# A change to a kernel

A Trainium2 kernel in raw Bass. Each change is traced through the code before it is run; then its result is given, and at the end why.

## The inputs

From the reference program:

~~~python
D_MODEL = 1024
BATCH = 1
SEQ = 256
DEPTH = 2
MLA_HEADS = 8
QK_NOPE = 64
QK_ROPE = 32
V_HEAD = 64
Q_LORA = 256
KV_LORA = 256
ROPE_THETA = 10000.0
ATTN_BLOCK = 128
SC_GROUPS = 8
SC_WIDTH = 512
SC_K = 3
CF_GROUPS = 8
CF_WIDTH = 512
CF_K = 31
GM_GROUPS = 4
GM_WIDTH = 512
GM_CHUNK = 128
N_BRANCH = 4
FFN_HIDDEN = -(-8 * D_MODEL // (3 * 256)) * 256
N_IN = Q_LORA + KV_LORA + QK_ROPE + 3 * SC_WIDTH + 2 * CF_WIDTH + 2 * GM_WIDTH + N_BRANCH * D_MODEL
EPS = 1e-6
CHUNK = 64
N_MEM = 256
NORM_EPS = 1e-6
NEG_INF = -1e30
RWKV_HEADS = 8
RWKV_HEAD_DIM = 64
RWKV_DIM = RWKV_HEADS * RWKV_HEAD_DIM
RWKV_DECAY_RANK = 64
RWKV_A_RANK = 64
RWKV_V_RANK = 32
RWKV_GATE_RANK = 128
RWKV_LNX_EPS = 1e-5 * RWKV_HEAD_DIM
RWKV_SIZES = (RWKV_DIM, RWKV_DIM, RWKV_DIM, RWKV_DECAY_RANK, RWKV_A_RANK, RWKV_GATE_RANK)
RWKV_COLS = sum(RWKV_SIZES)
DSA_HEADS = 8
DSA_HEAD_DIM = 64
DSA_DIM = DSA_HEADS * DSA_HEAD_DIM
IDX_HEADS = 8
IDX_DIM = 64
DSA_TOPK_MAX = 256
Q_BLOCK = 128
def setup_inputs(seed=0):
    out = dict(first_inputs(seed))
    for name, value in second_inputs(seed + 1).items():
        if name != "x":
            out[name + "_2"] = value
    return out
def setup_inputs(seed=0):
    import zlib
    import numpy as np
    out = dict(_drawn_inputs(seed))
    spreads = {}
    factors = {'mla_q_norm': 7.928,
     'mla_kv_norm': 5.704,
     'cf_conv_b': 2.674,
     'cf_ln_b': 4.345,
     'gm_ln_b': 3.812,
     'gm_bs': 5.0,
     'gate_b': 4.464,
     'norm_mix_2': 5.937,
     'rwkv_w2_2': 25.582,
     'rwkv_a0_2': 8.0,
     'rwkv_v0_2': 3.642,
     'rwkv_kk_2': 64.0,
     'rwkv_ka_2': 8.0,
     'rwkv_lnx_g_2': 64.0,
     'rwkv_lnx_b_2': 64.0,
     'dsa_q_norm_2': 55.007,
     'dsa_k_norm_2': 58.519,
     'idx_k_norm_2': 50.946,
     'norm_mem_2': 34.821,
     'mem_tok_norm_2': 31.7,
     'mem_q_norm_2': 33.262,
     'mem_k_norm_2': 33.202,
     'norm_ffn_2': 37.293,
     'moe_bias_2': 58.528,
     'rwkv_w0_2': 3.644}
    for name, (base, spread) in spreads.items():
        noise = np.random.default_rng([zlib.crc32(name.encode()), seed]).standard_normal(out[name].shape)
        drawn = base * np.exp(spread * noise) if base else spread * noise
        out[name] = jnp.asarray(drawn.astype(out[name].dtype))
    for name, factor in factors.items():
        out[name] = (out[name] * factor).astype(out[name].dtype)
    return out
~~~

## The kernel

This version passes the check below. Parts that the changes do not touch are left out, as marked.

~~~python
import numpy as np
from contextlib import ExitStack
import concourse.bass as bass
from concourse import mybir
S = 256
F32 = mybir.dt.float32
F32R = mybir.dt.float32r
I32 = mybir.dt.int32
U32 = mybir.dt.uint32
ALU = mybir.AluOpType
ACT = mybir.ActivationFunctionType
AXX = mybir.AxisListType.X
MUL, ADD, SUB, MAX, MIN = ALU.mult, ALU.add, ALU.subtract, ALU.max, ALU.min
# ... lines 14 to 37 left out
class Ring:
    def __init__(self, views):
        self.views, self.now, self.i = views, [None] * len(views), 0
    def take(self):
        n = len(self.views)
        i = next(j % n for j in range(self.i, self.i + n) if self.now[j % n] is None or self.now[j % n].out != "held")
# ... lines 44 to 49 left out
    def next(self, name, inc=1):
        if name not in self.sem:
            self.sem[name] = self.ctx.enter_context(self.nc.semaphore(name))
            self.count[name] = 0
        self.count[name] += inc
        return self.sem[name], self.count[name]
# ... lines 56 to 58 left out
    def wait_ge(self, *signals):
        for sem, value in flat(signals):
            if self.seen.get(sem.name, 0) < value:
                self.e.wait_ge(sem, value)
                self.seen[sem.name] = value
    def tick(self, ins):
        ins.then_inc(self.own)
        self.n += 1
        return self.own, self.n
def flat(signals):
    r = []
    for s in signals:
        if isinstance(s, list):
            r += flat(s)
        elif s is not None:
# ... lines 74 to 121 left out
C2 = float(np.float32(np.round((TWO_PI - C1) * 2**20) / 2**20))
C3 = float(TWO_PI - C1 - C2)
MAGIC = 12582912.0
CDE = float(np.exp(-0.5) / 2)
GELU = float(np.sqrt(2 / np.pi))
def build(nc, ctx, ins, out):
    P = Signals(nc, ctx)
# ... lines 129 to 144 left out
    RS = sb("RS", 4 * 48)
# ... lines 146 to 177 left out
    def big(off, *shape, dt=F32):
        n = int(np.prod(shape))
        assert off + n <= ARENA, (off, shape)
        placed[0] += 1
        v = nc.alloc_sbuf_tensor_at(f"b{placed[0]}_{off}", [128, n], dt, offset=arena_at + 4 * off)[:, :]
        if len(shape) == 1:
            return v
        if len(shape) == 2:
            return v.rearrange("p (a b) -> p a b", b=shape[1])
        if len(shape) == 3:
            return v.rearrange("p (a b c) -> p a b c", b=shape[1], c=shape[2])
        return v.rearrange("p (a b c d) -> p a b c d", b=shape[1], c=shape[2], d=shape[3])
    def big2(off, *shape):
        n = int(np.prod(shape))
        return [big(off, *shape, dt=F32R), big(off + n, *shape, dt=F32R)]
    def bc(ap, n):
        return ap.unsqueeze(1).broadcast_to([ap.shape[0], n, ap.shape[-1]])
# ... lines 195 to 197 left out
        st = Step(kind)
# ... lines 199 to 202 left out
        b.ps = b.v
# ... lines 204 to 234 left out
    def unit_of(src, m, n, rows=None):
        u = Step("unit")
        u.i = len(units)
        u.src, u.m, u.n, u.rows = src, m, n, rows
# ... lines 239 to 241 left out
        u.raw = P.next(f"w_raw{f}" if rows is None else f"w_rows{f}", 16)
# ... lines 243 to 260 left out
    def gemm(kind, banks, kt, rhs, rdy, fields, ending=False):
        wide = SLOT // (kt * 128) if kt <= 4 else 1
        for n, blocks in enumerate(banks):
# ... lines 264 to 269 left out
            for t, (arr, b) in enumerate(blocks):
                for k0, k1 in chunks(kt):
                    b0 = b - b % wide
                    key = (id(arr), b0, k0)
                    if held is None or held[0] != key:
# ... lines 275 to 284 left out
    def split(dst, src, rdy, fac=1.0):
        st = step("split")
        st.dst, st.src, st.rdy, st.fac = dst, src, rdy, fac
        st.hi, st.lo = P.next("sp_hi"), P.next("sp_lo")
# ... lines 289 to 291 left out
        o.src, o.nt, o.bk, o.wait, o.end = src, nt, a_bank(full=False), [], None
# ... lines 293 to 301 left out
        st = step("square")
        st.sc, st.src, st.t0, st.rdy = Scr.take(), o.src[:, t0:t0 + 2, :], t0, rdy
        st.done = P.next("square")
        o.wait.append(st)
        sums_pe(o, keep)
    def mean_rs(src, nt, scale, eps, rdy, final=1.0, o=None):
        if o is None:
# ... lines 309 to 315 left out
        st = mean(o, scale, eps, final)
        yield
        return spread(st)
    def mean(o, scale, eps, final=1.0):
        st = step("mean")
        st.o, st.scale, st.eps, st.final, st.sc = o, scale, eps, final, Scr.take()
        emptied(o.bk)
        st.rs = P.next("rs")
        return st
    def spread(mn):
        st = step("spread")
        st.bk, st.sc, st.rdy = a_bank(), mn.sc, mn.rs
        mn.sc.out = st.bk.full
        return st.bk
    def head_rs(kind, src, nt, scale, eps, rdy, fields, heads=2, floor=None):
        w = heads
        bk = a_bank(full=False)
# ... lines 333 to 339 left out
        hr = step("hrs")
        hr.bk, hr.sums, hr.sc, hr.n = bk, st.done, Scr.take(), nt * 2 * w
        hr.scale, hr.eps, hr.floor = scale, eps, floor
        emptied(bk)
        hr.rs = P.next("rs")
        yield
        done = []
        for t0 in range(0, nt, 2):
            st = step(kind)
            st.m, st.t0, st.w, st.bk, st.sc, st.rdy, st.src = min(2, nt - t0), t0, w, a_bank(), hr.sc, hr.rs, src
            fields(st)
            done.append(emptied(st.bk))
        hr.sc.out = st.bk.full
        return done
    def rmsnorm(src, nt, gkey, l, dst, rdy, war=None, o=None):
        bk = yield from mean_rs(src, nt, 1.0 / (128 * nt), 1e-6, rdy, o=o)
# ... lines 356 to 370 left out
    def next_head():
        stage_no[0] += 1
        if stage_no[0] < len(HEADS):
            off = HEADS[stage_no[0]][2]
            xg[0] = h2 if off is None else big2(off, 8, S)
# ... lines 376 to 380 left out
        st = step("x_parts")
        st.p, st.gains, st.rdy = p, [vec(key, l, 2 * p + u) for u in range(2)], x_ready[p]
        st.dst = [d[:, 2 * p:2 * p + 2, :] for d in xg[0]]
        st.hi, st.lo = [P.next("xp_hi") for _ in range(2)], [P.next("xp_lo") for _ in range(2)]
# ... lines 385 to 387 left out
    def x_low(xp):
        if xp is not None:
# ... lines 390 to 394 left out
    class Wide:
# ... lines 396 to 411 left out
        def take_out(self, fields, raw):
            then = []
            for n, (b, us, pieces) in enumerate(self.jobs):
# ... lines 415 to 417 left out
                if raw is not None:
# ... lines 419 to 421 left out
            while then:
                then = [g for g in [f() for f in then if f is not None] if g is not None]
    def raw_fields(st, raw):
        st.rsb = raw.rsb
# ... lines 426 to 428 left out
    def start(kind, banks, fields, parts):
# ... lines 430 to 441 left out
        raw.rhs, raw.rdy = kcols(xg[0]), dict(xg_rdy)
# ... lines 443 to 447 left out
        mn = mean(x_sums[0], 1.0 / 1024, 1e-6)
        w.part(parts[-1], 8)
        bk = spread(mn)
        st = step("rsb")
        st.bk, st.war = bk, list(rsb_read)
# ... lines 453 to 470 left out
    def normed_x(raw):
        toks, before = {}, None
# ... lines 473 to 475 left out
        for t in range(0, 8, 2):
# ... lines 477 to 481 left out
            if before is not None:
# ... lines 483 to 488 left out
    def residual_rms(m, rdy, fac, o):
        sums_pe(o)
        mn = mean(o, fac * fac / 1024, 1e-6, fac)
        bk = spread(mn)
# ... lines 493 to 516 left out
    def ld(queue, slot, dst, src, rdy=None):
        st = step("load")
        st.dst, st.src, st.rdy, st.queue = dst, src, rdy, queue
        st.done = P.next("ld_" + slot, 16)
        return st.done
    def take_up(dst, src, war=None):
# ... lines 523 to 525 left out
    def attention(nh, q, kk, scale, v, dst, dv, rdy, nks=(256, 256), pen=None):
        kept, turned, done = {}, {}, []
        for h in range(nh + 2):
            if h < nh:
                st = step("scores" if pen is None else "scores_pen")
                st.q, st.kk, st.nks, st.scale, st.rdy, st.pen = q(h), kk(h), nks, scale, rdy, pen
                st.bk, st.sc, st.st, st.su = a_bank(), Scr.take(), Stat.take(), Stat.take()
                st.p3 = pair(st.sc.v)
                if pen is None:
# ... lines 535 to 572 left out
        first.sc, first.sc2 = Scr.take(), Scr.take()
        first.pos, first.freq, first.ld = pos.partition_broadcast(128), freq, P.next("ld_pos", 16)
        done = []
# ... lines 576 to 587 left out
    def block1_mix(l):
# ... lines 589 to 607 left out
        zero = step("zeros")
# ... lines 609 to 735 left out
                    q_turn(qr.pop(0))
                yield
            st = step("values1")
            st.bks = [bank(Gb) for _ in range(2)]
            st.rhs, st.rdy, st.V, st.pieces = kcols([x[:, 2:4, :] for x in CP2]), ck, V, []
            for g in range(2):
                u = unit(w_ukv, 4 * g, 4, 0, 2)
                st.pieces.append([piece(u, 0, tb, 0, 2) for tb in range(2)])
            st.split_to = u.i + 1 + AHEAD
            for tb in range(2):
                st.bks[tb].full, st.bks[tb].at = st.pieces[1][tb].mark, st.bks[tb].i
                vd.append(emptied(st.bks[tb]))
            yield
        def rest():
            cd2 = []
            def to_cc(n, st):
                st.dst, st.src, st.war = ZS[:, 2 * n:2 * n + 2, 1:257], pair(st.bk.ps[:, :]), zero.zs
                cd2.append(emptied(st.bk))
            def to_x(n, st):
                st.z, st.c = ZS[:, 2 * n:2 * n + 2, 1:257], cd2[n]
                cd2[n] = emptied(st.bk)
            yield from paced(gemm("copy", pairs(wb, 4, 4), 8, rhs, hall, to_cc), W1R)
            yield from paced(gemm("times", pairs(wb, 8, 4), 8, rhs, hall, to_x), W1R)
            sd = []
            for t in range(4):
                st = step("short")
                st.t, st.l, st.sc, st.ZS, st.B, st.rdy, st.b = t, l, Scr.take(), ZS, Bc, list(cd2), list(bd)
                st.y = P.next("short_y")
                st.done = st.sc.out = P.next("short")
                sd.append(st.done)
            yield
            ud, vd = [], []
            def to_u(n, st):
                gelu_fields(st, 512, row(GU[:, 2 * n:2 * n + 2, :]), st.bk.ps[:, :])
                ud.append(st.done)
            yield from paced(gemm("gelu", pairs(wb, 20, 4), 8, rhs, hall, to_u), W1R)
            st = step("values2")
            st.bks = [bank(Gb) for _ in range(2)]
            st.rhs, st.rdy, st.pieces = rhs, hall, []
            st.k0s = range(0, 8, 2)
            for g in range(4):
                u = unit(ins["w_gv"][l], g, 1, 0, 8)
                st.pieces.append([piece(u, 0, tb, 0, 8) for tb in range(2)])
            st.split_to = u.i + 1 + AHEAD
            for tb in range(2):
                st.bks[tb].full, st.bks[tb].at = st.pieces[3][tb].mark, st.bks[tb].i
            vals = st
            for tb in range(2):
                st = step("gm_norm")
# ... lines 785 to 791 stand in the diff
            yield GW
            gd = []
            for g in range(4):
                st = step("gm_mix")
                st.g, st.bk, st.GV, st.WS, st.GR, st.GU, st.rdy, st.ws, st.gr, st.sc = g, a_bank(), GV, WS, GR, GU, vd, t_ws, t_gr, Scr.take()
                emptied(st.bk)
                st.u = ud
                st.done = st.sc.out = P.next("gm_mix")
                gd.append(st.done)
            yield
            late["s"] = split(BcS, Bc, sd)
            yield
            late["g"] = split(GUS, GU, gd)
            yield
        def gating():
            hb = step("half_bias")
            hb.sc, hb.l = Scr.take(), l
            hb.done = P.next("half_bias")
            gates = []
            yield from gemm("glu", pairs(wb, 16, 4), 8, rhs, hall, to_g)
            def to_gate(n, st):
                st.dst, st.hb, st.b = G[:, n:n + 1, :], hb.sc.v[:, n:n + 1], hb.done
                gates.append(emptied(st.bk))
            yield from gemm("gate1", [[(wb, b)] for b in range(28, 60)], 8, rhs, hall, to_gate)
            hb.sc.out = gates[-1]
            late["gates"] = gates
        weave([main(), rest(), conv()], WT1, gating(), FILL1)
        M = big(11264, 8, S)
        M2 = big2(13312, 8, S)
        mt = {}
        for b, (src, key, W) in enumerate(((BcS, "s", "w_o_sc"), (GUS, "g", "w_o_gm"), (CYS, "y", "w_o_cf"), (CP2, "o", "w_o_mla"))):
            gb = {"s": 1, "g": 3, "y": 2, "o": 0}[key]
            def to_m(n, st, b=b, gb=gb):
                st.b, st.M, st.G = b, row(M[:, 2 * n:2 * n + 2, :]), row(G[:, 8 * gb + 2 * n:8 * gb + 2 * n + 2, :])
                st.gates = [late["gates"], late["od"]]
                emptied(st.bk)
                if b == 0:
                    mt[n] = st.bk.out
                    return
                st.sc, st.m = Scr.take(), mt[n]
                st.done = st.sc.out = mt[n] = P.next("merge")
                if b == 3:
                    mt[n] = split([x[:, 2 * n:2 * n + 2, :] for x in M2], M[:, 2 * n:2 * n + 2, :], st.done)
            yield from gemm("merge", pairs(ins[W][l], 0, 8), 4, kcols(src), late[key], to_m)
        Y = big(0, 8, S)
        yd, ys = [], sums(Y, 8)
        gread = list(mt.values())
        yield from gemm_late("y_out", pairs(ins["w_out"][l], 0, 8), kcols(M2), {k: mt[k // 2] for k in range(8)}, y_out(Y, "npo", l, gread, ys, yd))
        residual_rms(Y, yd, 0.5, ys)
    def first_up(Wg, Wu, nt, F2, parts, side=None, read=None):
        fd, late = {}, []
        def to_f(j0):
            def f(n, st):
# ... lines 845 to 847 left out
                if read is not None:
# ... lines 849 to 860 left out
        beside = side(raw) if side is not None else iter(())
# ... lines 862 to 870 left out
    def ffn_up(Wg, Wu, nt, F2, hd, war, gate=None, rdy=None, j0=0):
        fd = {}
        def to_f(n, st):
# ... lines 874 to 877 left out
            if gate is not None:
# ... lines 879 to 902 left out
    after = []
# ... lines 904 to 916 left out
    def block2_mix(l):
# ... lines 918 to 920 left out
        CS = big(0, 15, S)
        CP = big(12032, 15, 257)
        zero = step("zero2")
        zero.CP, zero.rdy = CP, list(x_ready)
        zero.done = P.next("zero")
        md = []
        def mixed(st, t0, m, pp, srcs):
            st.CP, st.CS, st.t0, st.m, st.pp, st.srcs, st.l, st.zero = CP, CS, t0, m, pp, srcs, l, zero.done
# ... lines 929 to 1001 left out
        def rwkv():
# ... lines 1003 to 1028 left out
            kn = yield from head_rs("kk_norm", KK, 4, 1.0, 0.0, [st.done], kk_fields, floor=1e-24)
# ... lines 1030 to 1257 left out
        mt, done = {}, {}
# ... lines 1259 to 1286 left out
        def memory():
# ... lines 1288 to 1296 left out
            for t in range(0, 8, 2):
# ... lines 1298 to 1300 left out
                if first is not None:
# ... lines 1302 to 1310 left out
            yield from paced(gemm("copy", pairs(ins["mem_wkv_2"][l], 0, 4), 8, kcols(MH), dict(mh), to_k), W2K)
# ... lines 1312 to 1325 left out
        before = stage_end[0]
# ... lines 1327 to 1348 left out
        st = step("values3_out")
        st.bks, st.V, st.war = vals.bks, V, before
# ... lines 1351 to 1362 left out
    def block2_moe():
# ... lines 1364 to 1381 left out
        IDF, IDI = big(31344, 3, 35), big(31456, 3, 35, dt=I32)
# ... lines 1383 to 1475 left out
        def rows_unit(t, i, name, at, n):
            if t.rows is None:
# ... lines 1478 to 1590 left out
    def pe_program(e):
        E = Engine(e, own["pe"])
# ... lines 1593 to 1598 left out
        def turn(o, l):
            return e.transpose(o, l, IDENT[0:l.shape[0], 0:l.shape[0]])
        def gemm_step(st):
            E.wait_ge(st.bk.free)
            byk = isinstance(st.rdy, dict)
# ... lines 1604 to 1614 left out
        def wide(st):
            E.wait_ge(st.bk.free)
            for p in st.pieces:
                E.wait_ge(p.u.hi)
                E.wait_ge(p.u.lo)
                for k in range(st.k0, st.k1):
                    E.wait_ge(st.rdy[k])
                    c = slice(k * 128, (k + 1) * 128)
                    r = product(st.bk.ps[:, p.t * S:(p.t + 1) * S], (p.u.whi[:, c], p.u.wlo[:, c]), st.rhs(k), k + p.t == 0, k == 7 and p is st.pieces[-1])
# ... lines 1624 to 1987 left out
        table = dict(xt_turn=xt_turn, ranks=ranks, pick=pick, gather=gather, tile_gate=tile_up, tile_value=tile_up, tile_turn=tile_turn,
# ... lines 1989 to 1994 left out
        for st in steps:
            if st.kind in table:
                table[st.kind](st)
    def act_program(e):
        E = Engine(e, own["act"])
        made = [0]
        def high_parts(upto):
            for u in units[made[0]:upto]:
                E.wait_ge(u.raw)
                if u.split_after is not None:
# ... lines 2005 to 2007 left out
        def load(st):
# ... lines 2009 to 2011 left out
        def split_step(st):
            E.wait_ge(st.rdy)
            e.activation(st.dst[0], st.src, ACT.Copy, scale=st.fac).then_inc(st.hi[0])
# ... lines 2015 to 2018 left out
        def x_parts(st):
            E.wait_ge(st.rdy, t_vec)
            for u in range(2):
                e.activation(st.dst[0][:, u, :], x3[:, 2 * st.p + u, :], ACT.Copy, scale=st.gains[u]).then_inc(st.hi[u][0])
# ... lines 2023 to 2029 left out
        def y_out(st):
# ... lines 2031 to 2034 left out
            for u in range(2):
                ins = e.activation(st.dst[:, u, :], st.bk.ps[:, u * S:(u + 1) * S], ACT.Copy, scale=st.gains[u])
            ins.then_inc(st.bk.out[0])
        def up_gate(st):
            s = st.sc.v
            E.wait_ge(st.gp)
            e.activation(s[:, S:2 * S], s[:, 0:S], ACT.Tanh, scale=0.5).then_inc(st.th[0])
# ... lines 2042 to 2049 left out
        def glu(st):
            E.wait_ge(st.sc.free)
            E.wait_ge(st.bk.full)
            e.activation(st.sc.v, st.bk.ps[:, :], ACT.Tanh, scale=0.5).then_inc(st.bk.out[0])
# ... lines 2054 to 2065 left out
        def scores(st):
            E.wait_ge(st.max)
            E.wait_ge(st.sc.free, st.su.free)
            for b in range(2):
                ins = e.activation(st.p3[:, b, :], pair(st.bk.ps[:, :])[:, b, :], ACT.Exp, bias=st.st.v[:, 2 + b:3 + b],
                                   scale=float(st.scale), accum_out=st.su.v[:, b:b + 1])
# ... lines 2072 to 2088 left out
        def conv_z(st):
            E.wait_ge(st.sc.free)
            E.wait_ge(st.z)
            e.activation(pair(st.sc.v), st.CY[:, 2 * st.p:2 * st.p + 2, :], ACT.Tanh, scale=0.5).then_inc(st.th[0])
        def gelu(st):
# ... lines 2094 to 2098 left out
            e.activation(s, s, ACT.Tanh, scale=GELU).then_inc(st.th[0])
        def gate1(st):
            E.wait_ge(st.b)
            E.wait_ge(st.bk.full)
            e.activation(st.dst[:, 0, :], st.bk.ps[:, 0:S], ACT.Tanh, bias=st.hb, scale=0.5).then_inc(st.bk.out[0])
        def gate2(st):
            E.wait_ge(st.bk.full)
            e.activation(st.dst, st.bk.ps[:, 0:S], ACT.Tanh, scale=0.5).then_inc(st.bk.out[0])
        def up(st):
            E.wait_ge(st.sc.free)
            E.wait_ge(st.bk.full)
            e.activation(st.sc.v[:, 0:S], st.bk.ps[:, 0:S], ACT.Tanh, scale=0.5).then_inc(st.th[0])
        def rope_load(st):
            E.wait_ge(st.sc.free)
            e.dma_start(st.sc.v[:, 0:S].bitcast(I32), st.pos).then_inc(st.ld[0], 16)
# ... lines 2114 to 2122 left out
        def rw_low(st):
# ... lines 2124 to 2126 left out
            e.activation(st.tw.v[:, S:2 * S], st.CS[:, 14, :], ACT.Tanh, scale=0.5).then_inc(st.g0[0])
        def decay(st):
            hb, p = st.lo.hb.v, st.p
            for b, dst, o in ((st.bks[0], st.LW, 0), (st.bks[1], st.AA, 4)):
                E.wait_ge(st.lo.hbd, st.rdy)
                E.wait_ge(b.full)
                for u in range(2):
                    t = 2 * p + u
                    ins = e.activation(dst[:, t, :], b.ps[:, u * S:(u + 1) * S], ACT.Tanh, bias=hb[:, o + t:o + t + 1], scale=0.5)
# ... lines 2136 to 2142 left out
        def v_mix(st):
# ... lines 2144 to 2146 left out
            for u in range(2):
                t = 2 * st.p + u
                ins = e.activation(st.sc.v[:, u * S:(u + 1) * S], st.bk.ps[:, u * S:(u + 1) * S], ACT.Tanh, bias=st.hb.hb.v[:, 8 + t:9 + t], scale=0.5)
# ... lines 2150 to 2160 left out
        def rw_receptance(st):
            pr = st.pr
            E.wait_ge(pr.a2)
            e.activation(pr.LW[:, :, :], pr.CUM[:, :, :], ACT.Exp, scale=-1.0).then_inc(pr.e3x[0])
# ... lines 2165 to 2213 left out
        def index(st):
            s3 = st.sc.v[:, 0:2 * st.nk].rearrange("p (e s) -> p e s", e=2)
            E.wait_ge(st.sc.free)
            for h, b in enumerate(st.bks):
                E.wait_ge(b.full)
                e.activation(s3[:, h, :], b.ps[:, 0:st.nk], ACT.Relu, scale=0.125).then_inc(b.out[0])
# ... lines 2220 to 2233 left out
        def pick(st):
            E.wait_ge(st.war)
            E.wait_ge(st.bk.full)
            e.activation(st.t.SELT, st.bk.ps[:, 0:S], ACT.Copy)
            e.activation(st.t.GC, st.bk.ps[:, S:S + 1], ACT.Copy, scale=0.5).then_inc(st.bk.out[0])
        def gather(st):
            if st.z == 0:
                E.wait_ge(st.war)
                E.wait_ge(st.bk.full)
                e.activation(row(st.t.XG[0][:, 4 * st.c:4 * st.c + 4, :]), st.bk.ps[:, :], ACT.Copy).then_inc(st.bk.out[0])
        def tile_gate(st):
            E.wait_ge(st.sc.free)
            E.wait_ge(st.bk.full)
            e.activation(st.sc.v[:, 0:st.w], st.bk.ps[:, 0:st.w], ACT.Tanh, scale=0.5).then_inc(st.th[0])
        def tile_turn(st):
            E.wait_ge(st.war)
            E.wait_ge(st.bk.full)
            e.activation(row(st.FT[0]), st.bk.ps[:, 0:128 * st.n], ACT.Copy).then_inc(st.hi[0])
        def tile_down(st):
            E.wait_ge(st.war)
            for c, b in enumerate(st.bks):
                E.wait_ge(b.full)
                e.activation(st.DD[0][:, c * 512:(c + 1) * 512], b.ps[:, :], ACT.Copy).then_inc(st.hi[c][0])
        table = dict(xt_turn=xt_turn, pick=pick, gather=gather, tile_gate=tile_gate, tile_turn=tile_turn, tile_down=tile_down,
                     load=load, split=split_step, square=square, x_parts=x_parts, rsb=rsb, v_first=v_first, y_out=y_out, y_out_w=y_out, up_gate=up_gate, up_gate_w=up_gate, hsums=hsums, copy=copy, glu=glu, q=q, values1=values1, values3_out=values3_out,
                     scores=scores, scores_pen=scores_pen, att_turn=att_turn, conv_z=conv_z, gelu=gelu, gm_norm=gelu, gate1=gate1,
                     gate2=gate2, up=up, rope_load=rope_load, rope_table=rope_table, shift=shift, rw_low=rw_low, decay=decay, v_low=v_low, v_mix=v_mix,
                     rw_decay=rw_decay, rw_new_key=rw_new_key, rw_receptance=rw_receptance, rw_keys=rw_keys, g_turn=g_turn, g_w=g_w,
                     g_double=g_double, g_merge_z=g_merge_z, g_solve=g_solve, g_out=g_out, g_state=g_state, keys2=keys2, keys2_turn=keys2_turn,
                     index=index, route=route, gate_row=gate_row)
        for st in steps:
            if st.kind in HAS_UNITS:
                high_parts(st.split_to)
            if st.kind in table:
                table[st.kind](st)
    def dve_program(e):
        E = Engine(e, own["dve"])
        made = [0]
        rs_end = [None]
        def low_parts(upto):
            for u in units[made[0]:upto]:
                E.wait_ge(u.hi)
                if u.split_after is not None:
                    E.wait_ge(u.split_after.free)
                e.tensor_tensor(u.wlo, u.buf, u.whi.bitcast(F32), SUB).then_inc(u.lo[0])
            made[0] = max(made[0], min(upto, len(units)))
        def tt(o, a, b, op):
            return e.tensor_tensor(o, a, b, op)
        def ts(o, a, s1, s2, op0, op1=None):
            if s2 is None:
                return e.tensor_scalar(o, a, s1, None, op0)
# ... lines 2285 to 2318 stand in the diff
            if st.fac == 1.0:
                tt(st.dst[1], st.src, st.dst[0].bitcast(F32), SUB).then_inc(st.lo[0])
            else:
                stt(st.dst[1], st.src, st.fac, st.dst[0].bitcast(F32), MUL, SUB).then_inc(st.lo[0])
        def mean(st):
# ... lines 2324 to 2334 stand in the diff
            E.wait_ge(st.bk.full)
            E.wait_ge(st.sc.free)
            for u in range(2):
                ins = stt(s3[:, u, :], st.src[:, st.t + u, :], st.gains[u], st.bk.ps[:, 0:S], MUL, MUL)
            ins.then_inc(st.done[0])
        def x_low(st):
            xp = st.xp
            for u in range(2):
                E.wait_ge(xp.hi[u])
                stt(xp.dst[1][:, u, :], x3[:, 2 * xp.p + u, :], xp.gains[u], xp.dst[0][:, u, :].bitcast(F32), MUL, SUB).then_inc(xp.lo[u][0])
        def scaled_rsb(st):
            s3 = pair(st.sc.v)
            E.wait_ge(st.rdy, t_vec)
            E.wait_ge(st.sc.free)
            for u in range(2):
                ins = stt(s3[:, u, :], x3[:, st.t + u, :], st.gains[u], RSB[:, :], MUL, MUL)
            ins.then_inc(st.done[0])
        def copy_rs(st):
            E.wait_ge(st.rsb, st.war)
            E.wait_ge(st.bk.full)
            tt(st.dst, pair(st.bk.ps[:, :]), bc(RSB[:, :], 2), MUL).then_inc(st.bk.out[0])
        def shift_rs(st):
            E.wait_ge(st.rsb, st.zero)
            E.wait_ge(st.bk.full)
            for i, (dst, src) in enumerate(st.srcs):
                r = RSB[64 * i:64 * i + st.pp, :]
                ins = tt(dst, src, bc(r, 2) if len(src.shape) == 3 else r, MUL)
            ins.then_inc(st.bk.out[0])
            shift(st)
        def up_gate(st):
            E.wait_ge(st.rsb, st.sc.free)
            E.wait_ge(st.bk.full)
            tt(st.sc.v[:, 0:S], st.bk.ps[:, 0:S], RSB[:, :], MUL).then_inc(st.gp[0])
        def up_rs(st):
            st = st.a
            s, ps = st.sc.v, st.bk.ps
            E.wait_ge(st.gp, st.th)
            E.wait_ge(E.tick(stt(s[:, S:2 * S], s[:, S:2 * S], 1.0, s[:, 0:S], ADD, MUL)))
            stt(s[:, 0:S], ps[:, S:2 * S], 0.5, s[:, S:2 * S], MUL, MUL).then_inc(st.bk.out[0])
            E.wait_ge(st.bk.out)
            tt(s[:, 0:S], s[:, 0:S], RSB[:, :], MUL).then_inc(st.done[0])
        def residual(st):
            E.wait_ge(st.rdy, st.sc.free)
            E.wait_ge(st.bk.full)
            tt(pair(st.sc.v), st.m, bc(st.bk.ps[:, 0:S], 2), MUL).then_inc(st.scaled[0])
            E.wait_ge(st.scaled)
            x = x3[:, 2 * st.p:2 * st.p + 2, :]
            tt(x, x, pair(st.sc.v), ADD).then_inc(st.done[0])
        def kr_rope(st):
# ... lines 2384 to 2396 left out
        def conv(st):
# ... lines 2398 to 2400 left out
            for t in range(4):
# ... lines 2402 to 2405 left out
                ins = stt(CY[:, t, :], CA[:, t, k:k + S], vec("cfw", l, 4 * k + t), CY[:, t, :], MUL, ADD)
# ... lines 2407 to 2418 left out
        def conv_z(st):
            p, CY = st.p, st.CY
            E.wait_ge(st.bk.full)
            for t in (2 * p, 2 * p + 1):
                ins = stt(CY[:, t, :], CY[:, t, :], vec("clg", st.l, t), st.bk.ps[:, 0:S], MUL, MUL)
# ... lines 2424 to 2432 left out
        def conv_y(st):
            z = st.a.CY[:, 2 * st.a.p:2 * st.a.p + 2, :]
            E.wait_ge(st.a.z, st.a.th)
            stt(z, pair(st.a.sc.v), 1.0, z, ADD, MUL).then_inc(st.done[0])
# ... lines 2437 to 2445 left out
        def scores(st):
# ... lines 2447 to 2450 left out
            ts(s[:, 2:4], s[:, 0:2], -float(st.scale), None, MUL).then_inc(st.max[0])
# ... lines 2452 to 2456 left out
        def scores_pen(st):
            s, su, p3, nks = st.st.v, st.su.v, st.p3, st.nks
            E.wait_ge(st.rdy, st.sc.free)
            E.wait_ge(st.bk.full)
            a = [None, None]
            for b in range(2):
                ins = stt(p3[:, b, 0:nks[b]], pair(st.bk.ps[:, :])[:, b, 0:nks[b]], float(st.scale), st.pen(b), MUL, ADD)
                if b:
                    ins.then_inc(st.bk.out[0])
                    a[b] = st.bk.out
                else:
                    a[b] = E.tick(ins)
            E.wait_ge(st.st.free)
            for b in range(2):
                E.wait_ge(a[b])
                m = E.tick(e.reduce_max(s[:, b:b + 1], p3[:, b, 0:nks[b]], AXX))
            E.wait_ge(m)
            ts(s[:, 2:4], s[:, 0:2], -1.0, None, MUL).then_inc(st.max[0])
            E.wait_ge(st.exp)
            E.wait_ge(E.tick(e.reciprocal(su[:, 2:4], su[:, 0:2])))
            for b in range(2):
                ins = ts(p3[:, b, 0:nks[b]], p3[:, b, 0:nks[b]], su[:, 2 + b:3 + b], None, MUL)
            ins.then_inc(st.p[0])
        def att_out(st):
            E.wait_ge(st.bk.full)
            e.tensor_copy(st.dst, st.bk.ps[0:st.dv, 0:S]).then_inc(st.bk.out[0])
        def times(st):
            E.wait_ge(st.c)
            E.wait_ge(st.bk.full)
            tt(st.z, pair(st.bk.ps[:, :]), st.z, MUL).then_inc(st.bk.out[0])
        def short(st):
            y, t, l = st.sc.v[:, 0:S], st.t, st.l
            E.wait_ge(st.sc.free)
            E.wait_ge(st.rdy)
            E.wait_ge(E.tick(ts(y, st.ZS[:, t, 0:S], vec("scw", l, t), None, MUL)))
            E.wait_ge(E.tick(stt(y, st.ZS[:, t, 1:257], vec("scw", l, 4 + t), y, MUL, ADD)))
            stt(y, st.ZS[:, t, 2:258], vec("scw", l, 8 + t), y, MUL, ADD).then_inc(st.y[0])
            E.wait_ge(st.y, st.b)
            tt(st.B[:, t, :], st.B[:, t, :], y, MUL).then_inc(st.done[0])
        def gelu(st):
            s = st.sc.v[:, 0:st.w]
            E.wait_ge(st.sq)
            E.wait_ge(E.tick(ts(s, s, 0.044715, 1.0, MUL, ADD)))
            tt(s, s, st.src, MUL).then_inc(st.in_[0])
            E.wait_ge(st.th)
            stt(st.dst, s, 1.0, st.src, ADD, MUL).then_inc(st.bk.out[0])
        def gm_norm(st):
            gelu(st)
            gv, s, a, b = st.GV, st.sc2.v, st.s1.v, st.s2.v
            E.wait_ge(st.done)
# ... lines 2507 to 2513 stand in the diff
            tt(gv, gv, st.GR[:, 512:1024], ADD).then_inc(st.norm[0])
        def gm_mix(st):
            E.wait_ge(st.sc.free, st.gr)
            E.wait_ge(st.bk.full)
            o = 1024 + st.g * 128
            tt(st.sc.v[:, 0:S].rearrange("p (n t) -> p n t", n=2), st.bk.ps[:, 0:S].rearrange("p (n t) -> p n t", n=2),
               bc(st.GR[:, o:o + 128], 2), ADD).then_inc(st.bk.out[0])
            E.wait_ge(st.bk.out, st.u)
            stt(st.GU[:, st.g, :], st.GU[:, st.g, :], 0.5, st.sc.v[:, 0:S], MUL, MUL).then_inc(st.done[0])
        def half_bias(st):
            E.wait_ge(st.sc.free, t_vec)
            ts(st.sc.v[:, 0:32], vec("gb", st.l, 0, 32), 0.5, None, MUL).then_inc(st.done[0])
        def merge(st):
            E.wait_ge(st.gates)
            if st.b == 0:
                E.wait_ge(st.bk.full)
                stt(st.M, st.G, 1.0, st.bk.ps[:, :], ADD, MUL).then_inc(st.bk.out[0])
                return
            E.wait_ge(st.sc.free)
            E.wait_ge(st.bk.full)
            stt(st.sc.v, st.G, 1.0, st.bk.ps[:, :], ADD, MUL).then_inc(st.bk.out[0])
            E.wait_ge(st.bk.out, st.m)
            tt(st.M, st.M, st.sc.v, ADD).then_inc(st.done[0])
        def up(st):
            s, ps = st.sc.v, st.bk.ps
            E.wait_ge(st.th)
            E.wait_ge(E.tick(stt(s[:, S:2 * S], s[:, 0:S], 1.0, ps[:, 0:S], ADD, MUL)))
            stt(s[:, 0:S], ps[:, S:2 * S], 0.5, s[:, S:2 * S], MUL, MUL).then_inc(st.bk.out[0])
            if st.gate is not None:
                E.wait_ge(st.bk.out, st.g)
                tt(s[:, 0:S], s[:, 0:S], st.gate, MUL).then_inc(st.gated[0])
        def add_x_step(st):
            E.wait_ge(st.before)
            E.wait_ge(st.bk.full)
            if st.fac == 1.0 and st.plain:
                tt(st.x, st.bk.ps[:, :], st.x, ADD).then_inc(st.bk.out[0])
            else:
                stt(st.x, st.bk.ps[:, :], st.fac, st.x, MUL, ADD).then_inc(st.bk.out[0])
        def add_x0(st):
            E.wait_ge(st.gb, st.sc.free)
            E.wait_ge(st.bk.full)
            tt(pair(st.sc.v), pair(st.bk.ps[:, :]), bc(st.gate, 2), MUL).then_inc(st.bk.out[0])
            E.wait_ge(st.bk.out, st.before)
            tt(st.x, st.sc.v, st.x, ADD).then_inc(st.done[0])
        def rope_table(st):
            ang, kx, o = st.a.sc.v[:, 256:512], st.a.sc2.v[:, 0:S], st.o
            shift_, add = ((0.25, np.pi / 2), (0.0, 0.0))[st.j]
            if st.j == 0:
                E.wait_ge(st.a.sc2.free, t_vec)
                E.wait_ge(st.a.ld)
                E.wait_ge(E.tick(ts(ang, st.a.sc.v[:, 0:S].bitcast(I32), st.a.freq, None, MUL)))
            E.wait_ge(E.tick(ts(kx, ang, float(1 / TWO_PI), float(shift_), MUL, ADD)))
            E.wait_ge(E.tick(ts(kx, kx, MAGIC, None, ADD)))
            E.wait_ge(E.tick(ts(kx, kx, -MAGIC, None, ADD)))
            E.wait_ge(E.tick(stt(o, kx, -C1, ang, MUL, ADD)))
            E.wait_ge(E.tick(stt(o, kx, -C2, o, MUL, ADD)))
            E.wait_ge(E.tick(stt(o, kx, -C3, o, MUL, ADD)))
            E.wait_ge(E.tick(ts(o, o, float(add), None, ADD)))
            ts(o, o, 3.1415925, -3.1415925, MIN, MAX).then_inc(st.ang[0])
        def shift(st):
            CP, CS, t0, m, pp = st.CP, st.CS, st.t0, st.m, st.pp
            E.wait_ge(st.bk.out)
            E.wait_ge(st.zero)
            a = E.tick(tt(CS[0:pp, t0:t0 + m, :], CP[0:pp, t0:t0 + m, 0:S], CP[0:pp, t0:t0 + m, 1:257], SUB))
            E.wait_ge(a)
            for t in range(t0, t0 + m):
                ins = stt(CS[0:pp, t, :], CS[0:pp, t, :], vec("mu", st.l, t)[0:pp, :], CP[0:pp, t, 1:257], MUL, ADD)
# ... lines 2581 to 2624 left out
        def gain_norm(st):
            E.wait_ge(st.bk.full)
            ps3 = pair(st.bk.ps[:, 0:st.m * S])
            for u in range(st.m):
                ins = stt(st.src[:, st.t0 + u, :], st.src[:, st.t0 + u, :], st.gains[u], ps3[:, u, :], MUL, MUL)
# ... lines 2630 to 2633 left out
        def rw_decay(st):
# ... lines 2635 to 2641 left out
            stt(pr.AR[:, :, :, 0, :], pr.KK[:, :, :].rearrange(by128, s=128), -1.0, pr.LW[:, :, :].rearrange(by128, s=128), MUL, MUL).then_inc(pr.a1[0])
# ... lines 2643 to 2662 left out
        def rw_keys_end(st):
# ... lines 2664 to 2668 left out
            for t in range(4):
                ins = stt(pr.BB[:, t, :], pr.r3[:, t, :], vec("rk", pr.l, t), pr.k3[:, t, :], MUL, MUL)
# ... lines 2671 to 2677 left out
        def heads(ps, n=8):
# ... lines 2679 to 2741 left out
        def y_center(st):
            yp = row(st.Y[:, 2 * st.p:2 * st.p + 2, :])
            E.wait_ge(st.bk.full)
            stt(yp, st.bk.ps[:, :], -1.0 / 64, yp, MUL, ADD).then_inc(st.bk.out[0])
        def y_gate(st):
            E.wait_ge(st.rdy, t_vec)
            for t in range(4):
                stt(st.Y[:, t, :], st.Y[:, t, :], vec("lxg", st.l, t), st.BB[:, t, :], MUL, ADD).then_inc(st.aff[t][0])
            for t in range(4):
                E.wait_ge(st.aff[t])
                ins = stt(st.Y[:, t, :], st.Y[:, t, :], vec("lxb", st.l, t), st.GG[:, t, :], ADD, MUL)
# ... lines 2753 to 2760 left out
        def index(st):
# ... lines 2762 to 2764 left out
            for h in range(2):
# ... lines 2766 to 2770 left out
                else:
                    E.wait_ge((E.own, E.n))
                    ins = stt(sco, s3[:, h, :], w, sco, MUL, ADD)
# ... lines 2774 to 2778 left out
        def index_mask(st):
            sco = st.SCO[:, st.b0:st.b0 + st.nk]
            E.wait_ge(E.tick(ts(sco, sco, float(8 ** -0.5), None, MUL)))
# ... lines 2782 to 2843 left out
        def tile_gate(st):
            v = st.sc.v[:, 0:st.w]
            E.wait_ge(st.th)
            stt(v, v, 1.0, st.bk.ps[:, 0:st.w], ADD, MUL).then_inc(st.bk.out[0])
        def tile_value(st):
            E.wait_ge(st.a.bk.out, st.t.sides, st.war)
            E.wait_ge(st.bk.full)
            stt(st.FF, st.bk.ps[:, 0:st.w], st.t.GC, st.a.sc.v[:, 0:st.w], MUL, MUL).then_inc(st.bk.out[0])
        def tile_turn(st):
            E.wait_ge(st.hi)
            tt(row(st.FT[1]), st.bk.ps[:, 0:128 * st.n], row(st.FT[0]).bitcast(F32), SUB).then_inc(st.bk.out[0])
        def tile_down(st):
            for c, b in enumerate(st.bks):
                E.wait_ge(st.hi[c])
                tt(st.DD[1][:, c * 512:(c + 1) * 512], b.ps[:, :], st.DD[0][:, c * 512:(c + 1) * 512].bitcast(F32), SUB).then_inc(b.out[0])
        def over(st):
            E.wait_ge(st.rdy)
            E.wait_ge(E.tick(ts(st.OV, st.RK[:, 17:24], 128.5, None, ALU.is_gt)))
            E.wait_ge(E.tick(e.tensor_tensor_scan(st.ORD, ONES[:, 0:7], st.OV, 0.0, MUL, ADD)))
            for j in range(3):
                n = E.tick(stt(st.PICK[:, j, :], st.ORD, float(j + 1), st.OV, ALU.is_equal, MUL))
            E.wait_ge(n)
            E.wait_ge(E.tick(tt(st.TMP, st.PICK, bc(IOTA8[:, 0:7], 3), MUL)))
            E.wait_ge(E.tick(e.reduce_sum(st.EJ[:, 0, :], st.TMP, AXX)))
            for i, rows in ((1, 1024.0), (2, 1408.0), (0, 2048.0)):
                n = E.tick(ts(st.EJ[:, i, :], st.EJ[:, 0, :], rows, None, MUL))
                if i == 2:
                    E.wait_ge(n)
            E.wait_ge(n)
            for j in range(3):
                for i, c0, c1 in ((0, 0, 16), (1, 16, 24), (2, 24, 35)):
                    n = E.tick(ts(st.IDF[:, j, c0:c1], st.ROWS[:, 0:c1 - c0], st.EJ[:, i, j:j + 1], None, ADD))
            E.wait_ge(n)
            e.tensor_copy(st.IDI.rearrange("p j n -> p (j n)"), st.IDF.rearrange("p j n -> p (j n)")).then_inc(st.done[0])
        def over_tokens(st):
            j, sel = st.j, bc(st.PICK[:, st.j, :], 2)
            E.wait_ge(st.rdy)
            for src, dst in ((st.GT, st.OVG), (st.MASK, st.OVM), (st.RK[:, 0:16].rearrange("p (b n) -> p b n", b=2), st.OVR)):
                E.wait_ge(E.tick(tt(st.TMP, src[:, :, 1:8], sel, MUL)))
                n = E.tick(e.reduce_sum(dst[:, j, :], st.TMP, AXX))
                E.wait_ge(n)
            ts(st.OVR[:, j, :], st.OVR[:, j, :], -128.0, None, ADD).then_inc(st.done[0])
        table = dict(xt_turn=xt_turn, ranks=ranks, choose=choose, gather=gather, tile_gate=tile_gate, tile_value=tile_value, tile_turn=tile_turn,
                     tile_down=tile_down, scatter=add_x_step, over=over, over_tokens=over_tokens,
                     split=split_step, x_low=x_low, scaled_rsb=scaled_rsb, copy_rs=copy_rs, copy_rs_w=copy_rs, shift_rs=shift_rs, shift_rs_w=shift_rs,
                     up_gate=up_gate, up_gate_w=up_gate, up_rs=up_rs,
                     mean=mean, hrs=hrs, scaled=scaled, residual=residual, kr_rope=kr_rope, glu=glu, conv=conv,
                     conv_mean=conv_mean, conv_z=conv_z, conv_y=conv_y, q_turn=q_turn, scores=scores, scores_pen=scores_pen, att_out=att_out, times=times,
                     short=short, gelu=gelu, gm_norm=gm_norm, gm_mix=gm_mix, half_bias=half_bias, merge=merge, up=up, add_x=add_x_step, add_x_w=add_x_step,
                     add_x0=add_x0, rope_table=rope_table, shift=shift, rw_low=rw_low, decay=decay, cumsum=cumsum, v_low=v_low, v_mix=v_mix,
                     kk=kk, kk_norm=head_scaled, y_norm=head_scaled, gain_norm=gain_norm, rw_decay=rw_decay, rw_new_key=rw_new_key,
                     rw_receptance=rw_receptance, rw_keys=rw_keys, rw_keys_end=rw_keys_end, rw_bonus=rw_bonus, g_product=g_product, g_low=g_low,
                     g_diag=g_diag, g_double=g_double, g_merge=g_merge, g_state=g_state, g_out=g_out, state=state, y_state=y_state, y_center=y_center,
                     y_gate=y_gate, rope2=rope2, index=index, index_mask=index_mask, top8=top8, penalty=penalty, route=route, gate_diag=gate_diag)
        for st in steps:
            if st.kind in HAS_UNITS:
                low_parts(st.split_to)
            if st.kind in table:
# ... lines 2902 to 2907 stand in the diff
            e.memset(st.ZS[:, :, :], 0.0).then_inc(st.zs[0])
        def zero2(st):
            E.wait_ge(st.rdy)
            e.memset(st.CP[:, :, 0:1], 0.0).then_inc(st.done[0])
        def load(st):
# ... lines 2913 to 2919 stand in the diff
        for u in units:
            if u.rows is not None:
                E.wait_ge(u.raw_after.hi)
                E.wait_ge(u.raw_after.lo)
                E.wait_ge(u.rows[1])
                e.indirect_dma_start(u.buf, None, u.src, bass.IndirectOffsetOnAxis(ap=u.rows[0], axis=0)).then_inc(u.raw[0], 16)
    def sp_program(e):
        E = Engine(e, own["sp"])
        e.dma_start(VEC[:, :], ins["vecs"]).then_inc(t_vec[0], 16)
        for i in range(4):
            e.dma_start(X[:, i * 512:(i + 1) * 512], ins["xT"][:, i * 512:(i + 1) * 512]).then_inc(t_x[i][0], 16)
        for u in units:
            if u.i == 2:
                e.dma_start(CST[:, :], ins["cst"]).then_inc(t_cst[0], 16)
            if u.rows is not None:
                continue
            if u.raw_after is not None:
                E.wait_ge(u.raw_after.hi)
                E.wait_ge(u.raw_after.lo)
            e.dma_start(u.buf.rearrange("p (m n) -> p m n", n=u.n), u.src).then_inc(u.raw[0], 16)
        for i in range(4):
            E.wait_ge(x_ready[i])
            e.dma_start(out[:, i * 512:(i + 1) * 512], X[:, i * 512:(i + 1) * 512]).then_inc(t_out[i][0], 16)
        for i in range(4):
            E.wait_ge(t_out[i])
    HAS_UNITS = {"tile_gate", "tile_value", "tile_down", "first_units", "wide", "copy_rs", "up_gate", "shift_rs", "y_out", "copy", "glu", "times", "gelu", "gate1", "gate2", "merge", "up", "add_x", "add_x0", "shift", "q", "values1", "values2",
                 "values3", "keys2"}
    with nc.Block() as block:
        @block.tensor
        def _(e):
            pe_program(e)
        @block.scalar
        def _(e):
            act_program(e)
        @block.vector
        def _(e):
            dve_program(e)
        @block.gpsimd
        def _(e):
            pool_program(e)
        @block.sync
        def _(e):
            sp_program(e)
def constants():
    c = np.zeros((128, NCST), np.float32)
    i = np.arange(128)
    c[:, 0:128] = np.eye(128)
    c[:, 128:256] = 1.0
    c[:, 256:384] = (i[:, None] // 64) == (i[None, :] // 64)
# ... lines 2969 to 2994 left out
def pack_vectors(inputs):
    cols = []
    for l in range(2):
        for key, name, n in VECS1 + VECS2:
# ... lines 2999 to 3006 left out
            if key == "mu":
                z = np.zeros(64, a.dtype)
# ... lines 3009 to 3018 left out
def blocks(a):
    lead, (k, n) = a.shape[:-2], a.shape[-2:]
# ... lines 3021 to 3023 left out
def row_pairs(a):
    l, k, n = a.shape
    return np.ascontiguousarray(a.reshape(l, k // 256, 2, 128, n).transpose(0, 1, 3, 2, 4)).reshape(l, k // 256, 128, 2 * n)
def padded(a, left, width):
    r = np.zeros((*a.shape[:-1], width), a.dtype)
    r[..., left:left + a.shape[-1]] = a
# ... lines 3030 to 3068 left out
def kernel(**inputs):
# ... lines 3070 to 3073 left out
    ins = {k: nc.dram_tensor("in_" + k, a.shape, mybir.dt.from_np(a.dtype), kind="ExternalInput").ap() for k, a in arrays.items()}
# ... lines 3075 to 3079 left out
~~~

## The check

Each version is built for the chip and then run in the instruction-level simulator with its race detector on. The run must end, and the outputs must be finite and agree with the reference within bounds. A version can fail by a data race, a semaphore race, a deadlock, NaN or inf, wrong values, a read of memory that it has not written, or a refusal by the build. The simulator fills memory that was never written with NaN and refuses most reads of bytes that still belong to an earlier tile.

## Change 1, to the kernel above

~~~diff
--- before.py
+++ after.py
@@ -785,7 +785,7 @@
                 st.bk, st.GV, st.GR, st.gr = vals.bks[tb], GV[:, tb, :], GR, t_gr
                 gelu_fields(st, 512, GV[:, tb, :], st.bk.ps[:, :])
                 st.s1, st.s2, st.sc2 = Stat.take(), Stat.take(), Scr.take()
-                st.norm = P.next("gm_norm")
+                st.mean, st.root, st.norm = P.next("gm_mean"), P.next("gm_root"), P.next("gm_norm")
                 st.sc2.out = st.s1.out = st.s2.out = st.norm
                 vd.append(st.norm)
                 yield
@@ -2285,34 +2285,15 @@
             return e.tensor_scalar(o, a, s1, s2, op0, op1)
         def stt(o, a, s, b, op0, op1):
             return e.scalar_tensor_tensor(out=o, in0=a, scalar=s, in1=b, op0=op0, op1=op1)
-        def rsqrt(dst, src, scale, eps, w, done, final=1.0, floor=None, out=None):
-            pp = src.shape[0]
-            v, t, y = RS[0:pp, 0:w], RS[0:pp, 48:48 + w], RS[0:pp, 96:96 + w]
-            by = float((1024 / 27 / final) ** 2)
+        def scaled_mean(src, scale, eps, w, done, root, final=1.0, floor=None):
+            v = RS[0:src.shape[0], 0:w]
+            by = float(1 / final ** 2)
             E.wait_ge(rs_end[0])
             if floor is None:
-                ins = ts(v, src, float(scale * by), float(eps * by), MUL, ADD)
+                ts(v, src, float(scale * by), float(eps * by), MUL, ADD).then_inc(done[0])
             else:
-                ins = ts(v, src, float(floor), by, MAX, MUL)
-            if out is not None:
-                ins.then_inc(out[0])
-                E.wait_ge(out)
-            else:
-                E.wait_ge(E.tick(ins))
-            E.wait_ge(E.tick(ts(y.bitcast(I32), v.bitcast(I32), -0.5, float(0x5f3759df), MUL, ADD)))
-            E.wait_ge(E.tick(tt(t, y, y, MUL)))
-            E.wait_ge(E.tick(tt(t, t, v, MUL)))
-            E.wait_ge(E.tick(stt(t, t, -10 / 3, t, ADD, MUL)))
-            E.wait_ge(E.tick(stt(y, t, 5.0, y, ADD, MUL)))
-            E.wait_ge(E.tick(stt(t, y, -1.0, y, MUL, MUL)))
-            E.wait_ge(E.tick(tt(t, t, v, MUL)))
-            ins = stt(dst, t, 64 / 3, y, ADD, MUL)
-            if done is None:
-                done = E.tick(ins)
-            else:
-                ins.then_inc(done[0])
-            rs_end[0] = done
-            return done
+                ts(v, src, float(floor), by, MAX, MUL).then_inc(done[0])
+            rs_end[0] = root
         def split_step(st):
             E.wait_ge(st.rdy)
             E.wait_ge(st.hi)
@@ -2324,11 +2305,11 @@
             o = st.o
             E.wait_ge(st.sc.free)
             E.wait_ge(o.end)
-            rsqrt(st.sc.v[:, 2:4], o.bk.ps[:, 0:2], st.scale, st.eps, 2, st.rs, final=st.final, out=o.bk.out)
+            scaled_mean(o.bk.ps[:, 0:2], st.scale, st.eps, 2, o.bk.out, st.rs, final=st.final)
         def hrs(st):
             E.wait_ge(st.sc.free)
             E.wait_ge(st.sums)
-            rsqrt(st.sc.v[:, 0:st.n], st.bk.ps[:, 0:st.n], st.scale, st.eps, st.n, st.rs, floor=st.floor, out=st.bk.out)
+            scaled_mean(st.bk.ps[:, 0:st.n], st.scale, st.eps, st.n, st.bk.out, st.rs, floor=st.floor)
         def scaled(st):
             s3 = pair(st.sc.v)
             E.wait_ge(st.rdy, t_vec)
@@ -2507,7 +2488,8 @@
             E.wait_ge(st.sc2.free, st.s1.free, st.s2.free)
             E.wait_ge(E.tick(e.bn_stats(s[:, 0:6], gv)))
             E.wait_ge(E.tick(e.bn_aggr(a[:, 0:2], s[:, 0:6])))
-            E.wait_ge(rsqrt(b[:, 0:1], a[:, 1:2], 1.0, 4e-6, 1, None))
+            scaled_mean(a[:, 1:2], 1.0, 4e-6, 1, st.mean, st.root)
+            E.wait_ge(st.root)
             E.wait_ge(E.tick(ts(gv, gv, a[:, 0:1], b[:, 0:1], SUB, MUL)))
             E.wait_ge(st.gr)
             E.wait_ge(E.tick(tt(gv, gv, st.GR[:, 0:512], MUL)))
@@ -2902,6 +2884,16 @@
                 table[st.kind](st)
     def pool_program(e):
         E = Engine(e, own["pool"])
+        e.memset(RS[:, 144:192], -0.5)
+        def mean(st):
+            E.wait_ge(st.o.bk.out)
+            e.tensor_tensor(st.sc.v[:, 2:4], RS[:, 0:2], RS[:, 144:146], ALU.pow).then_inc(st.rs[0])
+        def hrs(st):
+            E.wait_ge(st.bk.out)
+            e.tensor_tensor(st.sc.v[:, 0:st.n], RS[:, 0:st.n], RS[:, 144:144 + st.n], ALU.pow).then_inc(st.rs[0])
+        def gm_norm(st):
+            E.wait_ge(st.mean)
+            e.tensor_tensor(st.s2.v[:, 0:1], RS[:, 0:1], RS[:, 144:145], ALU.pow).then_inc(st.root[0])
         def zeros(st):
             E.wait_ge(st.rdy)
             e.memset(st.CA[:, :, :], 0.0).then_inc(st.ca[0])
@@ -2913,7 +2905,7 @@
             if st.queue == "pool":
                 E.wait_ge(st.rdy)
                 e.dma_start(st.dst, st.src).then_inc(st.done[0], 16)
-        table = dict(zeros=zeros, zero2=zero2, load=load)
+        table = dict(zeros=zeros, zero2=zero2, load=load, mean=mean, hrs=hrs, gm_norm=gm_norm)
         for st in steps:
             if st.kind in table:
                 table[st.kind](st)
~~~

### Trace

1. The diff, hunk by hunk.
 - gm_norm build step: adds semaphores `gm_mean` and `gm_root` beside `gm_norm`.
 - DVE: `rsqrt` goes. `scaled_mean` writes only `RS[0:pp, 0:w]`, increments `done` and sets `rs_end[0] = root`.
 - DVE `mean` and `hrs`: `done` is the bank's `out`, `root` is `st.rs`.
 - DVE gm_norm: increments `st.mean`, waits on `st.root`, then reads `b[:, 0:1]`.
 - Pool: a memset of `RS[:, 144:192]` to -0.5, and handlers `mean`, `hrs`, `gm_norm` that do `ALU.pow` from `RS` into `st.sc.v` or `st.s2.v`.
 - Pool table: three new entries.

2. Bounds. `RS = sb("RS", 4 * 48)` has 192 columns. The old code used 0:48, 48:96 and 96:144, so 144:192 is the last, free quarter. `mean` reads 0:2 and 144:146. `hrs` reads 0:n and 144:144+n; the old code already needed n at most 48, since t began at column 48, so 144+n stays at or below 192. `gm_norm` reads column 0 and column 144. Every read is inside the buffer.

3. Arithmetic. The old multiplier was (1024/27/final)^2, cancelling the constant of its polynomial. The new one is 1/final^2, so ((scale*m + eps)/final^2)^-0.5 = final/sqrt(scale*m + eps). With final = 0.5 and scale = 0.25/1024 this is the intended half factor. In the floor branch, max(src, 1e-24)^-0.5 is at most 1e12, finite in fp32. gm_norm has variance plus 4e-6, so the base stays positive. No NaN comes from here.

4. Operand legality. Does GpSimd touch PSUM? DVE reads `o.bk.ps` and leaves fp32 in `RS`; the pow inputs and outputs are all SBUF (`RS`, `sc.v`, `s2.v`). The Trainium skill's PSUM page bars GpSimd from PSUM, and that is respected. The skill does not say whether pow is allowed on this engine; nothing printed refuses it.

5. RS columns 0:w between DVE and Pool. First mean: DVE writes RS[0:2] and increments `o.bk.out`; Pool waits on that value, reads, and increments `rs` to 1. At the next `mean` or `hrs`, DVE runs `E.wait_ge(rs_end[0])`, which is rs >= 1, before overwriting RS. In the middle, at gm_norm tb=0, DVE waits for the previous `rs`, writes, increments gm_mean to 1, Pool increments gm_root to 1, and DVE waits on it. At tb=1 the values are 2 and 2. A following `mean` runs its `E.wait_ge(rs_end[0])` on gm_root >= 2. The write-after-read on RS closes every time.

6. Destination slots. Pool never waits on `st.sc.free`. DVE waits on it before `scaled_mean`, and the increment of `bk.out` comes from that later instruction, so Pool's wait covers the free signal transitively. For gm_norm, `sc2.free, s1.free, s2.free` precede the `mean` increment in the same way. The readers wait on `rs` (`st.rdy = mn.rs`) or on `root`. These accesses are ordered.

7. Semaphores. `rs` was incremented by DVE for both mean and hrs; now Pool alone increments it, in step order, while P.next numbers it as the steps are created. `gm_mean` has one incrementer (DVE), and `gm_root` one (Pool). The bank's `out` still has its one DVE increment. No wait can be met by a foreign increment on the printed lines.

8. Deadlock. Pool now executes mean and hrs in step order before its final loop of `indirect_dma_start`. Could a mean that needs a row unit stand before those gathers? Row units use `unit_of(..., rows)` in `block2_moe()`, which takes no layer. The old program already put every `zeros`, `zero2` and pool load before the gathers, so any later mixing block would already have hung; MoE is therefore the last stage. A mean inside MoE after its gathers is not shown, as those lines are left out. The norm feeding the routing precedes the row indices. No cycle follows from the printed lines.

9. Who writes RS[144:192] before the first pow? `e.memset(RS[:, 144:192], -0.5)` is Pool's first instruction. It carries no `then_inc`, and no wait follows it. The first mean's Pool code is `E.wait_ge(st.o.bk.out)` and then the pow reading `RS[:, 144:146]`. The value of `bk.out` comes from DVE's `scaled_mean`, whose chain runs through PE, ACT and the SP loads of X, none of which depends on Pool's memset. Is program order enough? The Trainium skill's GPSIMD page says completion of a Pool instruction gates only what waits on its semaphore and does not hold back the next one. Its explicit stale-byte case is a read of partitions written by another core; here core k writes and reads partitions 16k to 16k+15, which softens the hardware hazard but supplies no completion wait.

10. Could a later Pool instruction supply that order? `zeros` increments `ca` and `zs`, but Pool does not wait on either. From the second pow on, DVE's wait on rs >= 1 and its next increment bring a later order back to Pool. The first pow has no such path. Every comparable same-engine read after write in the printed code is closed by a semaphore: `E.wait_ge(E.tick(...))`, `E.wait_ge(st.scaled)`, `E.wait_ge(st.aff[t])`. The memset-to-pow pair is the exception, and a detector that orders dependent accesses by semaphores sees a write and a read of columns 144:146 with nothing between them.

11. Weighing. The numeric replacement, the RS reuse, the slots and the semaphore counts hold. The remaining fault is the unsignalled memset read by the first Pool pow, present on every schedule and met at the first norm. The one doubt is whether the detector accepts program order within this engine for the same partitions. The forecast is a reported data race on RS[144:146].

Verdict before the run: it fails with a data race (chance of passing: 36 in 100).

### Result

The version failed with a data race.

~~~text
RaceCondition: Single-core race (core 0)
READ(RS) without proper synchronization with prior op WRITE(RS) which is Pool instruction #5, but this READ is only synchronized with Pool instructions through #4.
Prior Instruction I-34958 :  PL Memset out=[dt.float32@RS_set+144:[[192, 128], [1, 48]]] mode=Const constant=3204448256 
Current Instruction I-34966 :  PL TensorTensor wait:S[ps4_out]>=1 out=[dt.float32@SC_set+2:[[3072, 128], [1, 2]]] in=[dt.float32@RS_set:[[192, 128], [1, 2]], dt.float32@RS_set+144:[[192, 128], [1, 2]]] op=AluOpType.pow  update:S[rs]++1
~~~

## Trying a fix

Steps 9 and 10 found this: `PL Memset` I-34958 (Pool instruction #5) writes `RS_set+144`, and pow I-34966 reads it, waiting only on `ps4_out` and synchronized through #4. The memset needs a completion signal that Pool awaits before any pow.

~~~diff
--- before.py
+++ after.py
@@ -2885,5 +2885,5 @@
     def pool_program(e):
         E = Engine(e, own["pool"])
-        e.memset(RS[:, 144:192], -0.5)
+        E.wait_ge(E.tick(e.memset(RS[:, 144:192], -0.5)))
         def mean(st):
             E.wait_ge(st.o.bk.out)
~~~

`E.tick` makes the memset increment Pool's own semaphore, and the wait for that count stands before every handler, so all three kinds of pow are covered. The memset waits for nothing, so no cycle arises. Column and slot use stay unchanged. What remains is a fault that the first race hid: a wait order in a left-out step, a gather that Pool reaches after a `mean`, or values from pow. The printed chains favour a pass. Chance of passing: 82 in 100.

The patched version passed the check.

The pass confirms that the missing completion order was the fault, and shows that no second fault met by this check lay behind it; the patched version was not run on a chip. The patch cures the fault and keeps the whole change. It gives up any overlap of the memset with Pool's first steps. A wait for the memset's count, placed in the `mean`, `hrs` and `gm_norm` handlers, would also do. The forecast's risk in left-out steps did not show.

## Why change 1 failed

The rule comes from the message: the checker does not take Pool program order as ordering a write before a later read. Before the change, `rsqrt` did its work on DVE with constants as immediates, and no printed Pool instruction read `RS`.

Only the checker objects, likely. Memset and pow start at the same partition, so each Q7 core reads what it wrote itself; the Trainium skill's GPSIMD page asks for a wait where a different core wrote the bytes.

The trace in hindsight. The forecast was right, and steps 9 and 10 decided it. Step 9 says "Pool's first instruction"; it is the first that `pool_program` emits, but the message counts it as Pool instruction #5. The message names only the first pow, so it does not test step 10's "From the second pow on"; its words "synchronized with Pool instructions through #4" count Pool's instructions as a prefix, which fits that step. Step 8 rests on left-out lines: "MoE is therefore the last stage" is inferred, and a norm after the gathers stayed unseen. The first result settles step 11's doubt: program order on Pool does not satisfy the detector even for the same partitions. The pass of the patched version settles, for the build and the simulator, that pow is accepted on Pool and that the new Pool handlers bring no deadlock.

To carry over. When a change makes one Pool instruction write bytes that a later one reads, a constant fill included, look for an explicit drain of Pool between them, or for a semaphore increment that comes no earlier than the completion of the write and for a wait that covers it before the first read; this checker does not accept Pool program order, and a wait on a DVE signal independent of the write does not help.
